# A change to a kernel

A Trainium2 kernel in Tile. Each change is traced through the code before it is run; then its result is given, and at the end why.

## The inputs

From the reference program:

~~~python
D_MODEL = 1024
BATCH = 1
SEQ = 1024
DEPTH = 1
DEC_BATCH = 8
DEC_SEQ = 8
PAST_LEN = 8192
PAGE_SIZE = 128
N_MEM = 256
D_A = 384
D_B = 384
N_XHEADS = 4
XHEAD_DIM = 64
D_X = N_XHEADS * XHEAD_DIM
D_MIX = D_A + D_B + D_X
CONV_A = 3
CONV_B = 31
SPLIT_SIZES = (D_A, D_A, D_A, D_A, D_B, D_B, D_B, D_X, D_X)
D_IN = 4 * D_A + 3 * D_B + 2 * D_X
EPS = 1e-6
kernel_name = "hybrid_shortconv_conformer_memxattn_step"
_first_inputs = setup_inputs
_narrow_inputs = setup_inputs
~~~

The reference program's inputs, by name, type and shape:

~~~text
x_prompt: float32 [1, 1024, 1024]
x_sample: float32 [8, 8, 1024]
state_conv_a: float32 [1, 8, 2, 384]
state_conv_b: float32 [1, 8, 30, 384]
cache_mem_k: float32 [1, 8, 256, 4, 64]
cache_mem_v: float32 [1, 8, 256, 4, 64]
mem_prompt: float32 [1, 256, 1024]
g_norm: float32 [1, 1024]
w_in: float32 [1, 1024, 3200]
w_conv_a: float32 [1, 3, 384]
b_conv_a: float32 [1, 384]
w_conv_b: float32 [1, 31, 384]
b_conv_b: float32 [1, 384]
ln_g: float32 [1, 384]
ln_b: float32 [1, 384]
w_out: float32 [1, 1024, 1024]
g_mem: float32 [1, 1024]
w_mem_k: float32 [1, 1024, 256]
w_mem_v: float32 [1, 1024, 256]
g_final: float32 [1024]
~~~

## The kernel

This version passes the check below.

~~~python
from collections import deque
from contextlib import ExitStack
import concourse.bass as bass
import concourse.tile as tile
from concourse import mybir
from concourse._compat import with_exitstack
from concourse.masks import make_identity
F32 = mybir.dt.float32
F32R = mybir.dt.float32r
AF = mybir.ActivationFunctionType
ALU = mybir.AluOpType
AX = mybir.AxisListType
D = 1024
KT = 8
SEQ = 1024
NB = 8
NS = 64
NT = SEQ + NS
NMEM = 256
EPS = 1e-6
SCALE = 0.125
NBIG = 45
A0, A1, A2, A3, A4, A5 = 2, 9, 5, 3, 3, 1
S0, S1, S2, S3 = 4, 7, 6, 2
L0, L1, L2 = 1, 3, 2
T1, T2, T3 = 2, 2, 3
TAPPRI = 100
WARM = 8
HEAD = [(0, 256), (256, 384), (640, 448)]
REST = [(0, 384), (384, 384), (768, 320)]
NHEAD = 4
RAW = 640
@with_exitstack
def hybrid_trunk_kernel(
    ctx: ExitStack,
    tc: tile.TileContext,
    x_prompt, x_sample, state_conv_a, state_conv_b, cache_mem_k, cache_mem_v, mem_prompt,
    g_norm, w_in, w_conv_a, b_conv_a, w_conv_b, b_conv_b, ln_g, ln_b, w_out, g_mem,
    w_mem_k, w_mem_v, g_final,
    y_prompt, y_sample, nca_p, ncb_p, nmk, nmv, nca_s, ncb_s,
):
    nc = tc.nc
    S, G, T = nc.scalar, nc.gpsimd, nc.tensor
    last_v = [None]
    class Vector:
        def __getattr__(self, op):
            f = getattr(nc.vector, op)
            def call(*a, **k):
                r = f(*a, **k)
                last_v[0] = r.ins
                return r
            return call
    V = Vector()
    cst = ctx.enter_context(tc.tile_pool(name="cst", bufs=1))
    sml = ctx.enter_context(tc.tile_pool(name="sml", bufs=3))
    big = ctx.enter_context(tc.tile_pool(name="big", bufs=NBIG))
    mmp = ctx.enter_context(tc.tile_pool(name="mmp", bufs=4, space=bass.MemoryType.PSUM))
    sdp = ctx.enter_context(tc.tile_pool(name="sdp", bufs=4, space=bass.MemoryType.PSUM))
    uid = [0]
    def nm(s):
        uid[0] += 1
        return f"{s}_{uid[0]}"
    def B(s, dt=F32, cols=NT):
        return big.tile([128, cols], dt, tag="b", name=nm(s))
    def SD():
        return sdp.tile([128, 512], F32, tag="s", name=nm("sd"))
    def MM():
        return mmp.tile([128, 512], F32, tag="m", name=nm("mm"))
    def SM(s, cols):
        return sml.tile([128, cols], F32, tag=f"{s}{cols}", name=nm(s))
    pe_t, dve_t = [0.0], [0.0]
    steps, taps = deque(), deque()
    def mm(out, lhsT, rhs, start, stop, cost):
        T.matmul(out, lhsT, rhs, start=start, stop=stop)
        pe_t[0] += cost
    def mm3(out, lhs, rhs, n, first, last):
        mm(out, lhs[0], rhs[0], first, last, max(n / 2.4, 107))
    def tr(out, in_, n):
        T.transpose(out, in_, ident[:n, :n])
        pe_t[0] += 107
    def dv(ns):
        dve_t[0] += ns
    def run_taps(n):
        if not taps:
            return
        anchor = last_v[0]
        with tc.issue_after(anchor), tc.high_priority(offset=-TAPPRI):
            for _ in range(min(n, len(taps))):
                taps.popleft()()
    def taps_per(n):
        return 3 if n < NHEAD else T1 if n < 11 else T2 if n < 13 else T3
    def side():
        if steps:
            f = steps.popleft()
            if f is not None:
                f()
    def mk(f, *a):
        return lambda: f(*a)
    def flush_steps():
        while steps:
            side()
    epst = cst.tile([128, 1], F32, name="epst")
    warm = cst.tile([128, 1], F32, name="warm")
    ident = cst.tile([128, 128], F32, name="ident")
    identr = cst.tile([128, 128], F32R, name="identr")
    graw = cst.tile([8, 128], F32, name="graw")
    gT = cst.tile([128, 16], F32, name="gT")
    prm = [cst.tile([128, 54], F32, name=f"prm{j}") for j in range(3)]
    u_s = [cst.tile([128, 334], F32, name=f"us{j}") for j in range(3)]
    s_s = [cst.tile([128, 82], F32, name=f"ss{j}") for j in range(3)]
    qblk = cst.tile([128, 2, NB, 32], F32, name="qblk")
    gf = [None]
    def rstd_chain(ss, n, mean_n, rows=128):
        y = SM("y", n)
        S.activation(y[:rows], ss, AF.Sqrt, bias=epst[:rows], scale=1.0 / mean_n)
        v = SM("v", n)
        V.tensor_scalar(v[:rows], ss, 1.0 / mean_n, EPS, ALU.mult, ALU.add)
        y0 = SM("y0", n)
        V.reciprocal(y0[:rows], y[:rows])
        t = SM("t", n)
        V.tensor_tensor(t[:rows], y0[:rows], v[:rows], ALU.mult)
        t2 = SM("t2", n)
        V.tensor_tensor(t2[:rows], t[:rows], y0[:rows], ALU.mult)
        t3 = SM("t3", n)
        V.tensor_scalar(t3[:rows], t2[:rows], -0.5, 1.5, ALU.mult, ALU.add)
        dv(800)
        return y0, t3
    hh = [None] * KT
    hl = [None] * KT
    xt = [None] * 9
    xrows = [128] * 8 + [64]
    xcols = [i * 128 for i in range(9)]
    groups = [[0, 1], [2, 3, 4], [5, 6, 7, 8]]
    def x_src(i):
        return x_prompt[0, i * 128:(i + 1) * 128, :] if i < 8 else x_sample.rearrange("b t d -> (b t) d")
    def x_load(i):
        xt[i] = xt[i] or B("x", cols=D)
        if xrows[i] < 128:
            G.memset(xt[i][xrows[i]:], 0.0)
        nc.sync.dma_start(xt[i][:xrows[i]], x_src(i))
    class Norm:
        def __init__(self, ts, rows):
            self.ts, self.rows, self.n = ts, rows, len(ts)
            self.ss = SM("ss", self.n)
            if min(rows) < 128:
                G.memset(self.ss, 1.0)
        def square(self, i):
            r = self.rows[i]
            junk = B("junk", cols=D)
            S.activation(junk[:r], self.ts[i][:r], AF.Square, accum_out=self.ss[:r, i:i + 1])
        def square_v(self, i):
            junk = B("junk", cols=D)
            V.tensor_tensor_reduce(
                junk, self.ts[i], self.ts[i], 1.0, 0.0, ALU.mult, ALU.add, self.ss[:, i:i + 1]
            )
            dv(1130)
        def chain(self):
            self.y0, self.t3 = rstd_chain(self.ss, self.n, D)
        def factor(self):
            self.f = SM("f", self.n)
            V.tensor_tensor(self.f, self.y0, self.t3, ALU.mult)
        def scale_act(self, i):
            r, t = self.rows[i], self.ts[i]
            S.activation(t[:r], t[:r], AF.Copy, scale=self.f[:r, i:i + 1])
        def scale(self, i, eng=None):
            r, t = self.rows[i], self.ts[i]
            (eng or V).tensor_scalar(t[:r], t[:r], self.y0[:r, i:i + 1], self.t3[:r, i:i + 1], ALU.mult, ALU.mult)
            if eng is None:
                dv(660)
    def x_half(i, h, q):
        if h == 0:
            xt[i] = B("x", cols=D)
        q.dma_start(xt[i][:, h * 512:h * 512 + 512], x_src(i)[:, h * 512:h * 512 + 512])
    def rescale(k):
        a, b = hh[k][:, :RAW], hl[k][:, :RAW]
        t = B("t", cols=RAW)
        V.tensor_tensor(t, a.bitcast(F32), b.bitcast(F32), ALU.add)
        V.tensor_tensor(t, t, rrow[0], ALU.mult)
        S.copy(a, t)
        V.tensor_sub(b, t, a.bitcast(F32))
        dv(1900)
    def gm_T():
        ps = SD()
        T.transpose(ps[:, 0:8], graw, ident[:8, :8])
        V.tensor_copy(gT[:, 8:16], ps[:, 0:8])
    def x_T(c, k):
        x_ev(c, k, x_tr(c, k))
    def x_tr(c, k):
        off, n = HEAD[c]
        ps = SD()
        for i in groups[c]:
            o = xcols[i] - off
            tr(ps[:, o:o + 128], xt[i][:, k * 128:(k + 1) * 128], 128)
        return ps
    def x_ev(c, k, ps):
        x_ev_hi(c, k, ps)
        x_ev_lo(c, k, ps)
    def x_ev_hi(c, k, ps):
        off, n = HEAD[c]
        S.activation(hh[k][:, off:off + n], ps[:, :n], AF.Copy, scale=gT[:, k:k + 1])
    def x_ev_lo(c, k, ps):
        off, n = HEAD[c]
        V.scalar_tensor_tensor(
            hl[k][:, off:off + n], ps[:, :n], gT[:, k:k + 1],
            hh[k][:, off:off + n].bitcast(F32), ALU.mult, ALU.subtract,
        )
        dv(n / 0.96 + 130)
    order = (
        [("a", 0, 12), ("a", 1, 13), ("a", 2, 14), ("g", 0, 15)]
        + [("cg", 0, 3), ("v", 0, 6), ("bg", 0, 0), ("g", 1, 16), ("g", 2, 17)]
        + [("q", 0, 21), ("q", 1, 22)]
        + [(t, j, b + j) for j in (1, 2) for t, b in (("cg", 3), ("v", 6), ("bg", 0))]
        + [("zA", j, 9 + j) for j in range(3)]
        + [("zX", j, 23 + j) for j in range(2)]
        + [("zB", j, 18 + j) for j in range(3)]
    )
    NCT = len(order)
    raw, whi, wlo = {}, {}, {}
    hrw, hwh, hwl = [None] * 4, [None] * 4, [None] * 4
    def hsl(k):
        return slice((k % 2) * 512, (k % 2) * 512 + 512)
    def hw_load(k, q=nc.sync):
        if k % 2 == 0:
            hrw[k // 2] = B("wr", cols=D)
        c0 = order[0][2] * 128
        q.dma_start(hrw[k // 2][:, hsl(k)], w_in[0, k * 128:(k + 1) * 128, c0:c0 + 512])
    def hw_hi(k, copy):
        if k % 2 == 0:
            hwh[k // 2] = B("wh", F32R, D)
            hwl[k // 2] = B("wl", F32R, D)
        c0 = (k % 2) * 512
        for a in (range(c0, c0 + 512, 256) if k == 0 else ()):
            copy(hwh[0][:, a:a + 256], hrw[0][:, a:a + 256])
        if k:
            copy(hwh[k // 2][:, hsl(k)], hrw[k // 2][:, hsl(k)])
    def hw_lo(k):
        V.tensor_sub(hwl[k // 2][:, hsl(k)], hrw[k // 2][:, hsl(k)], hwh[k // 2][:, hsl(k)].bitcast(F32))
        dv(602)
    def w_block(n, k, lo):
        if n < NHEAD:
            o = (k % 2) * 512 + n * 128
            return (hwl if lo else hwh)[k // 2][:, o:o + 128]
        return (wlo if lo else whi)[n][:, k * 128:(k + 1) * 128]
    def w_load(n):
        if n >= NCT:
            return
        c0 = order[n][2] * 128
        raw[n] = B("wr", cols=D)
        nc.sync.dma_start(
            raw[n].rearrange("p (k c) -> p k c", k=KT),
            w_in[0, :, c0:c0 + 128].rearrange("(k p) c -> p k c", p=128),
        )
    def split(dst_hi, dst_lo, src, a, b):
        S.copy(dst_hi[:, a:b], src[:, a:b])
        V.tensor_sub(dst_lo[:, a:b], src[:, a:b], dst_hi[:, a:b].bitcast(F32))
        dv((b - a) / 0.96 + 69)
    def w_hi(n, copy):
        whi[n] = B("wh", F32R, D)
        wlo[n] = B("wl", F32R, D)
        for a in (0, 512):
            copy(whi[n][:, a:a + 512], raw[n][:, a:a + 512])
    def w_lo(n):
        for a in (0, 512):
            V.tensor_sub(wlo[n][:, a:a + 512], raw[n][:, a:a + 512], whi[n][:, a:a + 512].bitcast(F32))
            dv(602)
    def w_split(n, half):
        if n >= NCT:
            return
        if half == 0:
            whi[n] = B("wh", F32R, D)
            wlo[n] = B("wl", F32R, D)
        split(whi[n], wlo[n], raw[n], half * 512, half * 512 + 512)
    u_p = [None] * 3
    accB = [None] * 3
    W31, WA, BB, BA, LG, LB = 16, 47, 50, 51, 52, 53
    def tb(ap):
        return ap.rearrange("p (b t) -> p t b", b=NB)
    def queue_taps(j):
        w = prm[j][:, W31:W31 + 31]
        def tap(k):
            if k == 0:
                accB[j] = B("accB")
            acc = accB[j][:, :SEQ]
            src = u_p[j][:, k:k + SEQ]
            if k == 0:
                V.tensor_scalar(acc, src, w[:, 0:1], prm[j][:, BB:BB + 1], ALU.mult, ALU.add)
            else:
                V.scalar_tensor_tensor(acc, src, w[:, k:k + 1], acc, ALU.mult, ALU.add)
            dv(1200)
        reds = []
        def products(k0, nk):
            pr = B("prod", cols=D)
            p3 = pr[:, :nk * NS].rearrange("p (k i) -> p k i", i=NS)
            for k in range(nk):
                src = u_s[j][:, (k0 + k) * NB:(k0 + k) * NB + NS]
                S.activation(p3[:, k, :], src, AF.Copy, scale=w[:, k0 + k:k0 + k + 1])
            r = sml.tile([128, NS], F32, tag="red", name=nm("red"), bufs=2)
            V.reduce_sum(r, pr[:, :nk * NS].rearrange("p (k i) -> p i k", i=NS), axis=AX.X)
            dv(1000)
            reds.append(r)
        def total():
            V.scalar_tensor_tensor(
                tb(accB[j][:, SEQ:]), reds[0].rearrange("p (t b) -> p t b", b=NB), prm[j][:, BB:BB + 1],
                reds[1].rearrange("p (t b) -> p t b", b=NB), ALU.add, ALU.add,
            )
            dv(200)
        for k in range(31):
            taps.append(mk(tap, k))
            if k == 10:
                taps.append(mk(products, 0, 16))
            if k == 20:
                taps.append(mk(products, 16, 15))
        taps.append(total)
    sig = [None] * 3
    s_p = [None] * 3
    cgt = [None]
    tA = [None] * 3
    Q = [None] * 4
    aO = [None] * 2
    mh, ml = [None] * KT, [None] * KT
    ms = [None]
    def chunks(n):
        return HEAD if n < NHEAD else REST
    def pieces(ch):
        off, n = ch
        np_ = min(off + n, SEQ) - off
        return off, n, np_, n - np_
    rawc, rrow = [False], [None]
    def take(dst, ps, off, n):
        if rawc[0]:
            V.tensor_tensor(dst, ps[:, :n], rrow[0][:, off:off + n], ALU.mult)
            dv(n / 0.96 + 70)
        else:
            S.copy(dst, ps[:, :n])
    def us_new(j):
        return u_s[j][:, 240:304].rearrange("p (t b) -> p t b", b=NB)
    def ev_a(c, ps, j):
        off, n, p, s = pieces(c)
        if c[0] == 0:
            u_p[j] = B("u")
            G.memset(u_p[j][:, 0:30], 0.0)
        take(u_p[j][:, 30 + off:30 + off + p], ps, off, p)
        if s:
            S.copy(us_new(j), tb(ps[:, p:n]))
    def ev_g(c, ps, j):
        off, n, p, s = pieces(c)
        if c[0] == 0:
            sig[j] = B("sig")
        if j == 0:
            take(sig[j][:, off:off + n], ps, off, n)
            if s:
                S.activation(sig[0], sig[0], AF.Sigmoid)
                V.tensor_tensor(u_p[0][:, 30:30 + SEQ], u_p[0][:, 30:30 + SEQ], sig[0][:, :SEQ], ALU.mult)
                dv(1140)
        else:
            S.activation(sig[j][:, off:off + n], ps[:, :n], AF.Sigmoid)
            u = u_p[j][:, 30 + off:30 + off + p]
            V.tensor_tensor(u, u, sig[j][:, off:off + p], ALU.mult)
            dv(p / 0.96 + 70)
        if s:
            V.tensor_tensor(us_new(j), us_new(j), tb(sig[j][:, SEQ:NT]), ALU.mult)
            V.tensor_copy(u_s[j][:, 304:334], u_p[j][:, SEQ:SEQ + 30])
            dv(250)
            queue_taps(j)
    def ev_q(c, ps, j):
        off, n, p, s = pieces(c)
        if c[0] == 0:
            for i in range(2):
                Q[2 * j + i] = B("Q", F32R, SEQ)
        qs = [(Q[2 * j + i], slice(64 * i, 64 * i + 64), slice(64 - 64 * i, 128 - 64 * i)) for i in range(2)]
        for i, (q, a, b) in enumerate(qs):
            S.copy(q[a, off:off + p], ps[a, :p])
            if s:
                h = 2 * j + i
                S.copy(qblk[a, j, :, h * 8:h * 8 + 8], ps[a, p:n].rearrange("p (b t) -> p b t", b=NB))
        for q, a, b in qs:
            V.tensor_sub(q[b, off:off + p], ps[a, :p], q[a, off:off + p].bitcast(F32))
            dv(p / 0.96 + 70)
    def ev_cg(c, ps, j):
        off, n, _, _ = pieces(c)
        if cgt[0] is None or (c[0] == 0 and j):
            cgt[0] = B("cg")
        take(cgt[0][:, off:off + n], ps, off, n)
    def ev_v(c, ps, j):
        off, n, p, s = pieces(c)
        if c[0] == 0:
            s_p[j] = B("s")
            G.memset(s_p[j][:, 0:2], 0.0)
        V.tensor_tensor(s_p[j][:, 2 + off:2 + off + p], ps[:, :p], cgt[0][:, off:off + p], ALU.mult)
        dv(p / 0.96 + 70)
        if s:
            V.tensor_tensor(
                s_s[j][:, 16:80].rearrange("p (t b) -> p t b", b=NB),
                tb(ps[:, p:n]), tb(cgt[0][:, SEQ:NT]), ALU.mult,
            )
            V.tensor_copy(s_s[j][:, 80:82], s_p[j][:, SEQ:SEQ + 2])
            conv_a(j)
    def conv_a(j):
        if True:
            tA[j] = B("tA")
            ws = [prm[j][:, WA + k:WA + k + 1] for k in range(3)]
            b = prm[j][:, BA:BA + 1]
            o, os_ = tA[j][:, :SEQ], tb(tA[j][:, SEQ:])
            def ssl(k):
                return s_s[j][:, k * NB:k * NB + NS].rearrange("p (t b) -> p t b", b=NB)
            V.tensor_scalar(o, s_p[j][:, 0:SEQ], ws[0], b, ALU.mult, ALU.add)
            V.tensor_scalar(os_, ssl(0), ws[0], b, ALU.mult, ALU.add)
            for k in (1, 2):
                V.scalar_tensor_tensor(o, s_p[j][:, k:k + SEQ], ws[k], o, ALU.mult, ALU.add)
                V.scalar_tensor_tensor(os_, ssl(k), ws[k], os_, ALU.mult, ALU.add)
            dv(4000)
    def ev_bg(c, ps, j):
        off, n, _, _ = pieces(c)
        V.tensor_tensor(tA[j][:, off:off + n], ps[:, :n], tA[j][:, off:off + n], ALU.mult)
        dv(n / 0.96 + 70)
    sz = [None]
    def ev_z(c, ps, kk, src):
        off, n, p, s = pieces(c)
        if c[0] == 0:
            sz[0] = B("sz")
            mh[kk] = B("mh", F32R, SEQ)
            ml[kk] = B("ml", F32R, SEQ)
        m = src[:, off:off + n]
        S.activation(sz[0][:, off:off + n], ps[:, :n], AF.Silu)
        V.tensor_tensor(m, sz[0][:, off:off + n], m, ALU.mult)
        S.copy(mh[kk][:, off:off + p], m[:, :p])
        V.tensor_sub(ml[kk][:, off:off + p], m[:, :p], mh[kk][:, off:off + p].bitcast(F32))
        dv(2 * n / 0.96 + 140)
        if s:
            hi = ms[0][:, kk * 128:kk * 128 + 64]
            lo = ms[0][:, kk * 128 + 64:kk * 128 + 128]
            S.copy(hi, m[:, p:n])
            V.tensor_sub(lo, m[:, p:n], hi.bitcast(F32))
            dv(140)
    def evac(n, c, ps):
        kind, j, _ = order[n]
        c = chunks(n)[c]
        rawc[0] = n < NHEAD and c[0] < RAW
        if kind == "zA":
            ev_z(c, ps, j, tA[j])
        elif kind == "zB":
            ev_z(c, ps, 3 + j, accB[j])
        elif kind == "zX":
            ev_z(c, ps, 6 + j, aO[j])
        else:
            {"g": ev_g, "a": ev_a, "q": ev_q, "cg": ev_cg, "v": ev_v, "bg": ev_bg}[kind](c, ps, j)
    def pass_k(n, c, ps, p, k, last=2):
        off, N = chunks(n)[c]
        h = hl if p == 2 else hh
        mm(
            ps[:, :N], w_block(n, k, p == 1), h[k][:, off:off + N],
            p == 0 and k == 0, p == last and k == KT - 1, N / 2.4,
        )
    def pass_(n, c, ps, p):
        for k in range(KT):
            pass_k(n, c, ps, p, k)
            if k in (3, 7):
                side()
    def proj(n, c):
        ps = MM()
        for p in range(3):
            pass_(n, c, ps, p)
        evac(n, c, ps)
        run_taps(taps_per(n))
    stb = [None] * 2
    prw = [None]
    def load_params():
        q = nc.sync
        prow = prw[0] = B("prow", cols=384)
        G.memset(prow, 0.0)
        q.dma_start(prow[0:16, :], state_conv_a[0].rearrange("b p c -> (b p) c"))
        q.dma_start(prow[W31:W31 + 31, :], w_conv_b[0])
        q.dma_start(prow[WA:WA + 3, :], w_conv_a[0])
        q.dma_start(prow[BB:BB + 1, :], b_conv_b)
        q.dma_start(prow[BA:BA + 1, :], b_conv_a)
        q.dma_start(prow[LG:LG + 1, :], ln_g)
        q.dma_start(prow[LB:LB + 1, :], ln_b)
        for h in range(2):
            stb[h] = B("stb", cols=384)
            G.memset(stb[h][96:128], 0.0)
            q.dma_start(stb[h][:120], state_conv_b[0, 4 * h:4 * h + 4].rearrange("b p c -> (b p) c"))
        G.memset(qblk, 0.0)
    def params_T(j):
        ps = SD()
        cs = slice(j * 128, j * 128 + 128)
        tr(ps[:, 0:128], prw[0][:, cs], 128)
        tr(ps[:, 128:256], stb[0][:, cs], 128)
        tr(ps[:, 256:384], stb[1][:, cs], 128)
        V.tensor_copy(prm[j], ps[:, 0:54])
        V.tensor_copy(
            s_s[j][:, 0:16].rearrange("p (t b) -> p b t", b=NB),
            ps[:, 0:16].rearrange("p (b t) -> p b t", b=NB),
        )
        for h in range(2):
            V.tensor_copy(
                u_s[j][:, 0:240].rearrange("p (t b) -> p b t", b=NB)[:, 4 * h:4 * h + 4],
                ps[:, 128 + 128 * h:248 + 128 * h].rearrange("p (b t) -> p b t", b=4),
            )
        dv(700)
    mt = [None] * 2
    mT = {}
    wm = {}
    kv = [None]
    kvv = [None]
    KH, KL = [None], [None]
    def mem_load():
        for i in range(2):
            mt[i] = B("mem", cols=D)
            nc.sync.dma_start(mt[i], mem_prompt[0, i * 128:(i + 1) * 128, :])
    def mem_norm():
        n = Norm(mt, [128, 128])
        for i in range(2):
            n.square(i)
        n.chain()
        for i in range(2):
            n.scale(i)
    def mem_T(k2):
        if k2 == 0:
            for s in ("h0", "h1", "l0", "l1"):
                mT[s] = B("mT", F32R, D)
        ps = SD()
        for a in range(2):
            k = 2 * k2 + a
            for i in range(2):
                tr(ps[:, a * 256 + i * 128:a * 256 + i * 128 + 128], mt[i][:, k * 128:(k + 1) * 128], 128)
        for a in range(2):
            k = 2 * k2 + a
            hi = mT[f"h{k // 4}"][:, (k % 4) * 256:(k % 4) * 256 + 256]
            lo = mT[f"l{k // 4}"][:, (k % 4) * 256:(k % 4) * 256 + 256]
            p = ps[:, a * 256:a * 256 + 256]
            S.activation(hi, p, AF.Copy, scale=gT[:, 8 + k:9 + k])
            V.scalar_tensor_tensor(lo, p, gT[:, 8 + k:9 + k], hi.bitcast(F32), ALU.mult, ALU.subtract)
            dv(400)
    def wm_load(q):
        wm["r", q] = B("wmr", cols=D)
        r = wm["r", q].rearrange("p (a c) -> p a c", a=2)
        nc.sync.dma_start(r[:, :, 0:256], w_mem_k[0, q * 256:q * 256 + 256, :].rearrange("(a p) c -> p a c", p=128))
        nc.sync.dma_start(r[:, :, 256:512], w_mem_v[0, q * 256:q * 256 + 256, :].rearrange("(a p) c -> p a c", p=128))
    def wm_split(q, half):
        if half == 0:
            wm["h", q] = B("wmh", F32R, D)
            wm["l", q] = B("wml", F32R, D)
        split(wm["h", q], wm["l", q], wm["r", q], half * 512, half * 512 + 512)
    kvps = [None] * 2
    def kv_mm(q, i):
        if q == 0:
            kvps[i] = SD()
        for a in range(2):
            k = 2 * q + a
            for wk, hk in (("h", "h"), ("l", "h"), ("h", "l")):
                mm(
                    kvps[i], mT[f"{hk}{k // 4}"][:, (k % 4) * 256 + i * 128:(k % 4) * 256 + i * 128 + 128],
                    wm[wk, q][:, a * 512:a * 512 + 512],
                    k == 0 and wk == "h" and hk == "h", k == KT - 1 and hk == "l", 216,
                )
    def kv_ev(i):
        if i == 0:
            kv[0] = B("kv", cols=D)
            kvv[0] = B("kd", cols=D)
        S.copy(kv[0][:, i * 512:i * 512 + 512], kvps[i])
        for r in range(2):
            V.tensor_copy(
                kvv[0][:, i * 512:i * 512 + 512].rearrange("p (h r d) -> p h r d", h=4, r=2)[:, :, r, :],
                kvps[i][:, 0:256].rearrange("p (h d) -> p h d", h=4),
            )
        dv(700)
        nc.sync.dma_start(nmk[0, 0, i * 128:i * 128 + 128].rearrange("m h d -> m (h d)"), kv[0][:, i * 512:i * 512 + 256])
        nc.sync.dma_start(nmv[0, 0, i * 128:i * 128 + 128].rearrange("m h d -> m (h d)"), kv[0][:, i * 512 + 256:i * 512 + 512])
    def k_T(hp):
        if hp == 0:
            KH[0] = B("KH", F32R, D)
            KL[0] = B("KL", F32R, D)
        ps = SD()
        for a in range(2):
            for i in range(2):
                h = 2 * hp + a
                tr(ps[:, a * 256 + i * 128:a * 256 + i * 128 + 128], kvv[0][:, i * 512 + h * 128:i * 512 + h * 128 + 128], 128)
        sl = slice(hp * 512, hp * 512 + 512)
        S.copy(KH[0][:, sl], ps)
        V.tensor_sub(KL[0][:, sl], ps, KH[0][:, sl].bitcast(F32))
        dv(600)
    P_, PT, mx_, sm_ = {}, {}, {}, {}
    def at_scores(i):
        if i == 0:
            for p in range(2):
                aO[p] = B("aO")
        tk = slice(i * 128, i * 128 + 128)
        P_[i] = B("P", cols=D)
        mx = SM("mx", 4)
        nb = SM("nb", 4)
        sm_[i] = SM("sm", 4)
        bank = []
        for hp in range(2):
            ps = SD()
            bank.append(ps)
            for a in range(2):
                h = 2 * hp + a
                for n, kk in enumerate((KH[0], KL[0])):
                    mm(ps[:, a * 256:a * 256 + 256], Q[h][:, tk], kk[:, h * 256:h * 256 + 256], n == 0, n == 1, 109)
            V.reduce_max(mx[:, 2 * hp:2 * hp + 2], ps.rearrange("p (a b) -> p a b", a=2), axis=AX.X)
        V.tensor_scalar(nb, mx, -SCALE, None, ALU.mult)
        dv(1300)
        for h in range(4):
            S.activation(
                P_[i][:, h * 256:h * 256 + 256], bank[h // 2][:, (h % 2) * 256:(h % 2) * 256 + 256],
                AF.Exp, bias=nb[:, h:h + 1], scale=SCALE, accum_out=sm_[i][:, h:h + 1],
            )
    def at_norm(i):
        rc = SM("rc", 4)
        V.reciprocal(rc, sm_[i])
        dv(100)
        for h in range(4):
            p = P_[i][:, h * 256:h * 256 + 256]
            S.activation(p, p, AF.Copy, scale=rc[:, h:h + 1])
    def at_T(i):
        PT[i] = B("PT", cols=D)
        for q in range(2):
            ps = SD()
            for a in range(4):
                c = (q * 4 + a) * 128
                tr(ps[:, a * 128:a * 128 + 128], P_[i][:, c:c + 128], 128)
            S.copy(PT[i][:, q * 512:q * 512 + 512], ps)
    def at_pv(i):
        banks = [SD(), SD()]
        for hp in range(2):
            for t in range(4):
                for m in range(2):
                    for a in range(2):
                        h = 2 * hp + a
                        mm(
                            banks[hp][a * 64:a * 64 + 64, t * 128:t * 128 + 128],
                            kv[0][:, m * 512 + 256 + h * 64:m * 512 + 256 + h * 64 + 64],
                            PT[i + t][:, (h * 2 + m) * 128:(h * 2 + m) * 128 + 128],
                            m == 0, m == 1, 57,
                        )
        for hp in range(2):
            S.copy(aO[hp][:, i * 128:i * 128 + 512], banks[hp])
    kc, vc, KTs, Os, Pts = {}, {}, {}, {}, {}
    def c_load(g, p):
        b0 = g * 4 + 2 * p
        for d, src in ((kc, cache_mem_k), (vc, cache_mem_v)):
            d[g, p] = B("cache", cols=D)
            for i in range(2):
                nc.sync.dma_start(
                    d[g, p][:, i * 512:i * 512 + 512].rearrange("p (m c) -> p m c", m=2),
                    src[0, b0 + i].rearrange("(m p) h d -> p m (h d)", p=128),
                )
    def sa_T(g, bp, p):
        if bp == 0:
            KTs[g, p] = B("KTs", cols=D)
        ps = SD()
        for i in range(2):
            for m in range(2):
                c = (i * 2 + m)
                tr(ps[:, c * 128:c * 128 + 128], kc[g, bp][:, c * 256 + p * 128:c * 256 + p * 128 + 128], 128)
        o = KTs[g, p][:, bp * 512:bp * 512 + 512]
        S.copy(o, ps)
    def sa_scores():
        banks = [SD(), SD()]
        for g in range(2):
            for p in range(2):
                for b in range(4):
                    mm(
                        banks[g][b * 32:b * 32 + 32, 0:256], qblk[:, p, g * 4 + b, :],
                        KTs[g, p][:, b * 256:b * 256 + 256], p == 0, p == 1, 55,
                    )
        for g in range(2):
            ps = banks[g]
            mx, nb = SM("mx", 1), SM("nb", 1)
            P_["s", g] = B("Ps", cols=256)
            sm_["s", g] = SM("sm", 1)
            V.reduce_max(mx, ps[:, 0:256], axis=AX.X)
            V.tensor_scalar(nb, mx, -SCALE, None, ALU.mult)
            S.activation(P_["s", g], ps[:, 0:256], AF.Exp, bias=nb, scale=SCALE, accum_out=sm_["s", g])
            dv(500)
    def sa_norm(g):
        rc = SM("rc", 1)
        V.reciprocal(rc, sm_["s", g])
        V.tensor_scalar(P_["s", g], P_["s", g], rc, None, ALU.mult)
        dv(400)
    def sa_pT(g):
        ps = SD()
        for m in range(2):
            tr(ps[:, m * 128:m * 128 + 128], P_["s", g][:, m * 128:m * 128 + 128], 128)
        Pts[g] = B("Pts", cols=256)
        V.tensor_copy(Pts[g], ps[:, 0:256])
        dv(330)
    def sa_pv():
        banks = [SD(), SD()]
        for g in range(2):
            for m in range(2):
                for b in range(4):
                    mm(
                        banks[g][b * 32:b * 32 + 32, 0:256],
                        Pts[g][:, m * 128 + b * 32:m * 128 + b * 32 + 32],
                        vc[g, b // 2][:, (b % 2) * 512 + m * 256:(b % 2) * 512 + m * 256 + 256],
                        m == 0, m == 1, 55,
                    )
        for g in range(2):
            Os[g] = B("Os", cols=256)
            S.copy(Os[g], banks[g][:, 0:256])
    def sa_out(g):
        ps = SD()
        for p in range(2):
            tr(ps[:, p * 128:p * 128 + 128], Os[g][:, p * 128:p * 128 + 128], 128)
        for p in range(2):
            for i in range(2):
                h = 2 * p + i
                r = slice(i * 64, i * 64 + 64)
                V.tensor_copy(
                    aO[p][r, SEQ + g * 32:SEQ + g * 32 + 32].rearrange("p (b t) -> p b t", b=4),
                    ps[r, p * 128:p * 128 + 128].rearrange("p (b h t) -> p b h t", b=4, h=4)[:, :, h, :],
                )
        dv(500)
    def st_out():
        tb_ = B("ncb", cols=384)
        ta = B("nca", cols=384)
        ps = SD()
        for j in range(3):
            T.transpose(ps[:, j * 128:j * 128 + 128], u_s[j][:, 206:334], ident)
        pe_t[0] += 321
        S.copy(tb_, ps[:, :384])
        ps = SD()
        for j in range(3):
            T.transpose(ps[:18, j * 128:j * 128 + 128], s_s[j][:, 64:82], ident)
        pe_t[0] += 321
        S.copy(ta[:18], ps[:18, :384])
        for t in range(8):
            nc.sync.dma_start(ncb_s[0, :, 22 + t, :], tb_[34 + t * 8:34 + t * 8 + 8])
        nc.sync.dma_start(ncb_s[0, :, 0:22, :], state_conv_b[0, :, 8:30, :])
        nc.sync.dma_start(ncb_p[0, 0], tb_[98:128])
        for t in range(2):
            nc.sync.dma_start(nca_s[0, :, t, :], ta[t * 8:t * 8 + 8])
        nc.sync.dma_start(nca_p[0, 0], ta[16:18])
    lnx = {}
    lst = {}
    lncols = [i * 128 for i in range(8)] + [NT - 128]
    def ln_in(i):
        if i == 0:
            for s in ("sum", "sq"):
                lst[s] = SM(f"ln{s}", 9)
                G.memset(lst[s], 0.0)
        if i % 2 == 0:
            lnx[i // 2] = B("lnx", cols=768)
        ps = SD()
        for j in range(3):
            T.transpose(ps[:, j * 128:j * 128 + 128], accB[j][:, lncols[i]:lncols[i] + 128], ident)
        pe_t[0] += 321
        S.activation(
            lnx[i // 2][:, (i % 2) * 384:(i % 2) * 384 + 384], ps[:, :384], AF.Copy,
            accum_out=lst["sum"][:, i:i + 1],
        )
    def ln_mean():
        lst["nmu"] = SM("lnnmu", 9)
        V.tensor_scalar(lst["nmu"], lst["sum"], -1.0 / 384, None, ALU.mult)
        dv(100)
    def ln_sq(i):
        t = lnx[i // 2][:, (i % 2) * 384:(i % 2) * 384 + 384]
        junk = SD()
        S.activation(junk[:, :384], t, AF.Square, bias=lst["nmu"][:, i:i + 1], accum_out=lst["sq"][:, i:i + 1])
    def ln_rstd():
        y0, t3 = rstd_chain(lst["sq"], 9, 384)
        lst["r"] = SM("lnr", 9)
        V.tensor_tensor(lst["r"], y0, t3, ALU.mult)
    def ln_scale(i):
        t = lnx[i // 2][:, (i % 2) * 384:(i % 2) * 384 + 384]
        V.tensor_scalar(t, t, lst["nmu"][:, i:i + 1], lst["r"][:, i:i + 1], ALU.add, ALU.mult)
        dv(330)
    def ln_out(j, g):
        ps = SD()
        for n, i in enumerate(((0, 1, 2, 3), (4, 5, 6, 7), (8,))[g]):
            o = (i % 2) * 384 + j * 128
            tr(ps[:, n * 128:n * 128 + 128], lnx[i // 2][:, o:o + 128], 128)
        src = ps if g < 2 else ps[:, 64:128]
        n = 512 if g < 2 else NS
        S.activation(
            accB[j][:, g * 512:g * 512 + n], src, AF.Silu,
            bias=prm[j][:, LB:LB + 1], scale=prm[j][:, LG:LG + 1],
        )
    worder = [0, 1, 2, 6, 7, 3, 4, 5]
    wo_r, wo_h, wo_l = {}, {}, {}
    def wo_load(k):
        wo_r[k] = B("wor", cols=D)
        nc.sync.dma_start(wo_r[k], w_out[0, k * 128:(k + 1) * 128, :])
    def wo_split(k, half):
        if half == 0:
            wo_h[k] = B("woh", F32R, D)
            wo_l[k] = B("wol", F32R, D)
        split(wo_h[k], wo_l[k], wo_r[k], half * 512, half * 512 + 512)
    def out_tile(i, hook=None):
        sample = i == 8
        rows = 64 if sample else 128
        xr = xres[i]
        banks = [MM(), MM()]
        for n, k in enumerate(worder):
            if hook:
                hook(n)
            for f in range(2):
                cs = slice(f * 512, f * 512 + 512)
                if sample:
                    st = ms[0][:, k * 128:k * 128 + 128]
                    mm(banks[f], st, wo_h[k][:, cs], n == 0, False, 216)
                    mm(banks[f], st, wo_l[k][:, cs], False, n == KT - 1, 216)
                else:
                    out_mm(banks[f], i, n, k, cs, n == KT - 1)
        ss = SM("oss", 2)
        for f in range(2):
            cs = slice(f * 512, f * 512 + 512)
            if sample:
                t = B("half", cols=512)
                S.copy(t[:64], banks[f][64:128])
                V.tensor_tensor(xr[:64, cs], xr[:64, cs], t[:64], ALU.add)
            V.tensor_tensor(xr[:rows, cs], banks[f][:rows], xr[:rows, cs], ALU.add)
            junk = SD()
            S.activation(junk[:rows], xr[:rows, cs], AF.Square, accum_out=ss[:rows, f:f + 1])
        s1 = SM("os1", 1)
        V.tensor_tensor(s1[:rows], ss[:rows, 0:1], ss[:rows, 1:2], ALU.add)
        y0, t3 = rstd_chain(s1[:rows], 1, D, rows)
        dst = y_sample.rearrange("b t d -> (b t) d") if sample else y_prompt[0, i * 128:i * 128 + 128, :]
        r = SM("r", 1)
        V.tensor_tensor(r[:rows], y0[:rows], t3[:rows], ALU.mult)
        V.scalar_tensor_tensor(xr[:rows], xr[:rows], r[:rows], gf[0][:rows, :D], ALU.mult, ALU.mult)
        nc.sync.dma_start(dst, xr[:rows])
    def out_mm(bank, i, n, k, cs, last):
        w = cs.stop - cs.start
        a, b = mh[k][:, i * 128:i * 128 + 128], ml[k][:, i * 128:i * 128 + 128]
        mm(bank[:, :w], a, wo_h[k][:, cs], n == 0, False, w / 2.4)
        mm(bank[:, :w], b, wo_h[k][:, cs], False, False, w / 2.4)
        mm(bank[:, :w], a, wo_l[k][:, cs], False, last, w / 2.4)
    def out_last(i):
        xr = xres[i]
        yg = B("yg", cols=D)
        ss = SM("oss", 3)
        pre = SM("opre", 1)
        parts = [slice(0, 512), slice(512, 768), slice(768, 1024)]
        rh, rl = B("rh", F32R, 256), B("rl", F32R, 256)
        S.copy(identr, ident)
        split(rh, rl, xr[:, parts[2]], 0, 256)
        for f, cs in enumerate(parts):
            w = cs.stop - cs.start
            bank = MM()
            if f == 2:
                mm(bank[:, :w], identr, rh, True, False, w / 2.4)
                mm(bank[:, :w], identr, rl, False, False, w / 2.4)
            for n, k in enumerate(worder):
                out_mm(bank, i, n + (f == 2), k, cs, n == KT - 1)
            res = bank[:, :w] if f == 2 else xr[:, cs]
            if f < 2:
                V.tensor_tensor(res, bank[:, :w], res, ALU.add)
            junk = SD()
            S.activation(junk[:, :w], res, AF.Square, accum_out=ss[:, f:f + 1])
            if f == 1:
                V.tensor_tensor(pre, ss[:, 0:1], ss[:, 1:2], ALU.add)
                V.tensor_scalar(pre, pre, 1.0 / D, EPS, ALU.mult, ALU.add)
            V.scalar_tensor_tensor(yg[:, cs], res, -0.5, gf[0][:, cs], ALU.mult, ALU.mult)
        y, v, y0, t, r = (SM(n, 1) for n in ("y", "v", "y0", "t", "t3"))
        S.activation(y, ss[:, 2:3], AF.Sqrt, bias=pre, scale=1.0 / D)
        V.scalar_tensor_tensor(v, ss[:, 2:3], 1.0 / D, pre, ALU.mult, ALU.add)
        V.reciprocal(y0, y)
        V.scalar_tensor_tensor(t, y0, v, y0, ALU.mult, ALU.mult)
        V.scalar_tensor_tensor(r, t, -3.0, y0, ALU.add, ALU.mult)
        dst = y_prompt[0, i * 128:i * 128 + 128]
        for cs in (slice(0, 320), slice(320, 640)):
            V.tensor_scalar(yg[:, cs], yg[:, cs], r, None, ALU.mult)
            nc.sync.dma_start(dst[:, cs], yg[:, cs])
        cs = slice(640, 1024)
        S.activation(yg[:, cs], yg[:, cs], AF.Copy, scale=r)
        nc.scalar.dma_start(dst[:, cs], yg[:, cs])
    xres = {}
    def xres_load(i):
        xres[i] = B("xres", cols=D)
        nc.sync.dma_start(xres[i][:xrows[i]], x_src(i))
    def startup():
        V.memset(epst, EPS)
        make_identity(nc, ident)
        x_half(0, 0, nc.sync)
        nc.scalar.dma_start(graw, g_norm[0].rearrange("(k p) -> k p", p=128))
        x_half(1, 0, nc.sync)
        hw_load(0, nc.scalar)
        hw_load(1, nc.scalar)
        S.activation(warm, epst, AF.Sqrt)
        hw_load(2)
        for i in (0, 1):
            x_half(i, 1, nc.sync)
        for k in (3, 4, 5):
            hw_load(k)
        x_load(2)
        for k in (6, 7):
            hw_load(k)
        for i in range(3, 8):
            x_load(i)
        for k in range(KT):
            hh[k] = B("hh", F32R)
            hl[k] = B("hl", F32R)
        wps = MM()
        for _ in range(WARM):
            T.matmul(wps[:, :128], ident, ident, start=True, stop=True)
        xt[8] = B("x", cols=D)
        n0, n1, n2 = (Norm([xt[i] for i in g], [xrows[i] for i in g]) for g in groups)
        rrow[0] = B("rrow", cols=RAW)
        fb = B("fb", cols=RAW)
        def r_bc(norm, off):
            norm.chain()
            norm.factor()
            for i in range(norm.n):
                o = off + i * 128
                V.tensor_scalar(fb[:, o:o + 128], ident, 0.0, norm.f[:, i:i + 1], ALU.mult, ALU.add)
            dv(500)
        def r_tr(c):
            ps = SD()
            off, n = HEAD[c]
            for o in range(0, n, 128):
                tr(ps[:, o:o + 128], fb[:, off + o:off + o + 128], 128)
            return ps
        banks = [SD() for _ in range(4)]
        def x0_tr(k, i):
            tr(banks[k][:, i * 128:i * 128 + 128], xt[i][:, k * 128:(k + 1) * 128], 128)
        T.transpose(wps[:, 256:264], graw, ident[:8, :8])
        V.tensor_copy(gT[:, 0:8], wps[:, 256:264])
        for k in range(3):
            for i in (0, 1):
                x0_tr(k, i)
        acc = [MM() for _ in range(NHEAD)]
        def p(k, j):
            for n in range(NHEAD):
                pass_k(n, 0, acc[n], j, k, 1)
        def hi(k):
            x_ev_hi(0, k, banks[k])
        def lo(k):
            x_ev_lo(0, k, banks[k])
        def late(k):
            banks.append(SD())
            for i in (0, 1):
                x0_tr(k, i)
        hw_hi(0, V.tensor_copy)
        hi(0)
        hi(1)
        lo(0)
        hw_lo(0)
        p(0, 0)
        for i in (0, 1):
            x0_tr(3, i)
        hw_hi(1, S.copy)
        lo(1)
        hw_lo(1)
        p(0, 2)
        p(0, 1)
        hi(2)
        hi(3)
        lo(2)
        p(1, 0)
        hw_hi(2, S.copy)
        hw_lo(2)
        lo(3)
        p(1, 2)
        p(1, 1)
        x_load(8)
        mem_load()
        load_params()
        nc.sync.dma_start(graw, g_mem[0].rearrange("(k p) -> k p", p=128))
        w_load(NHEAD)
        late(4)
        late(5)
        p(2, 0)
        hw_hi(3, S.copy)
        hi(4)
        hi(5)
        hw_lo(3)
        lo(4)
        lo(5)
        p(2, 2)
        p(2, 1)
        late(6)
        late(7)
        p(3, 0)
        hw_hi(4, S.copy)
        hi(6)
        hi(7)
        hw_lo(4)
        lo(6)
        lo(7)
        p(3, 2)
        p(3, 1)
        n0.square(0)
        hw_hi(5, S.copy)
        hw_lo(5)
        p(4, 0)
        n0.square(1)
        p(4, 2)
        p(4, 1)
        hw_hi(6, S.copy)
        hw_lo(6)
        p(5, 0)
        hw_hi(7, S.copy)
        r_bc(n0, 0)
        hw_lo(7)
        p(5, 2)
        p(5, 1)
        t1 = [x_tr(1, 0), x_tr(1, 1)]
        p(6, 0)
        x_ev(1, 0, t1[0])
        x_ev(1, 1, t1[1])
        p(6, 2)
        p(6, 1)
        rps = r_tr(0)
        S.copy(rrow[0][:, :256], rps[:, :256])
        t1.append(x_tr(1, 2))
        x_ev_hi(1, 2, t1[2])
        for n in range(NHEAD):
            for j in (0, 2, 1):
                pass_k(n, 0, acc[n], j, KT - 1, 1)
            if n == 0:
                t1.append(x_tr(1, 3))
                x_ev_hi(1, 3, t1[3])
                n1.square(0)
            evac(n, 0, acc[n])
        x_ev_lo(1, 2, t1[2])
        x_ev_lo(1, 3, t1[3])
        acc = [MM() for _ in range(NHEAD)]
        for k in range(KT):
            if k > 3:
                x_ev(1, k, t1[k])
            for n in range(NHEAD):
                pass_k(n, 1, acc[n], 0, k)
            if k + 4 < KT:
                t1.append(x_tr(1, k + 4))
            if k in (4, 5):
                n1.square(k - 3)
        r_bc(n1, 256)
        for i in range(4):
            n2.square(i)
        n2.chain()
        n2.factor()
        n2.scale_act(0)
        n2.scale(1)
        n2.scale_act(2)
        n2.scale(3)
        for n in range(NHEAD):
            pass_(n, 1, acc[n], 1)
        rps = r_tr(1)
        V.tensor_copy(rrow[0][:, 256:RAW], rps[:, :RAW - 256])
        steps.extend([None, None])
        for k in range(KT):
            steps.append(mk(x_T, 2, k))
        for n in range(NHEAD):
            pass_(n, 1, acc[n], 2)
            evac(n, 1, acc[n])
        flush_steps()
    if True:
        with tc.manual_schedule():
            startup()
        steps.append(mk(params_T, 0))
        for k in range(KT):
            steps += [mk(rescale, k)] + [None] * (k % 2)
        w_load(NHEAD + 1)
        for h in range(2):
            steps.append(mk(w_split, NHEAD, h))
        steps.append(mem_norm)
        for j in (1, 2):
            steps += [mk(params_T, j), None]
        steps.append(gm_T)
        for n in (0, 3, 1, 2):
            proj(n, 2)
        flush_steps()
        for n in range(NHEAD, NCT):
            w_load(n + 2)
            kind, j, _ = order[n]
            if n == NHEAD:
                for q in range(2):
                    wm_load(q)
                for k in range(4):
                    steps += [mk(mem_T, k), None, None]
                for q in range(4):
                    for h in range(2):
                        steps += [mk(wm_split, q, h), None]
                    steps += [None] * 4
                    for i in range(2):
                        steps += [mk(kv_mm, q, i), None, None]
                    if q < 2:
                        steps.append(mk(wm_load, q + 2))
                steps += [mk(kv_ev, 0), mk(kv_ev, 1)] + [None] * 6 + [mk(k_T, 0), mk(k_T, 1)]
            if n == 10:
                flush_steps()
            if n == 11:
                c_load(0, 0)
                NO = [None]
                steps += NO * A0
                steps += [mk(at_scores, 0)] + NO * A1 + [mk(at_norm, 0)] + NO * A2
                for i in range(8):
                    nxt = i < 7
                    steps += ([mk(at_scores, i + 1)] if nxt else []) + NO * A3
                    steps += [mk(at_T, i)] + NO * A4
                    steps += ([mk(at_norm, i + 1)] if nxt else []) + ([mk(at_pv, i - 3)] if i % 4 == 3 else []) + NO * A5
            if n == 12:
                c_load(0, 1)
            if n == 13:
                c_load(1, 0)
            if n == 14:
                c_load(1, 1)
                for g in range(2):
                    for bp in range(2):
                        for p in range(2):
                            steps.append(mk(sa_T, g, bp, p))
                            steps.append(None)
                steps.append(sa_scores)
                steps += [None] * S0
                for g in range(2):
                    steps.append(mk(sa_norm, g))
                steps += [None] * S1
                for g in range(2):
                    steps.append(mk(sa_pT, g))
                steps += [None] * S2
                steps.append(sa_pv)
                steps += [None] * S3
                for g in range(2):
                    steps.append(mk(sa_out, g))
            if n == 17:
                ms[0] = B("ms", F32R, D)
                steps.append(st_out)
            if n == 19:
                run_taps(1000)
                for i in range(9):
                    steps += [mk(ln_in, i), None]
                steps += [ln_mean, None]
                for i in range(9):
                    steps += [mk(ln_sq, i)]
                steps += [None] * L0 + [ln_rstd] + [None] * L1
                for g in range(3):
                    for i in ((0, 1, 2, 3), (4, 5, 6, 7), (8,))[g]:
                        steps.append(mk(ln_scale, i))
                    for j in range(3):
                        steps += [None] * L2 + [mk(ln_out, j, g)]
            if n == 22:
                flush_steps()
                gf[0] = B("gf", cols=D)
                nc.sync.dma_start(gf[0], g_final.partition_broadcast(128))
                wo_load(worder[0])
                wo_load(worder[1])
                xres_load(0)
            if n == 23:
                for k in (0, 1):
                    steps += [None, mk(wo_split, worder[k], 0), None, mk(wo_split, worder[k], 1)]
                wo_load(worder[2])
            for i, c in enumerate((2, 0, 1) if n == NHEAD else (0, 1, 2)):
                proj(n, c)
                if i < 2:
                    w_split(n + 1, i)
        flush_steps()
        def hook(n):
            for m in ((2, 3) if n == 0 else (n + 3,)):
                if m < KT:
                    if worder[m] not in wo_r:
                        wo_load(worder[m])
                    wo_split(worder[m], 0)
                    wo_split(worder[m], 1)
        for m in range(3, 6):
            wo_load(worder[m])
        xres_load(1)
        seq = [0, 8, 1, 2, 3, 4, 5, 6, 7]
        xres_load(8)
        for n, i in enumerate(seq):
            if n + 2 < 9 and seq[n + 2] not in xres:
                xres_load(seq[n + 2])
            if n == 8:
                out_last(i)
            else:
                out_tile(i, hook if n == 0 else None)
_INS = [
    "x_prompt", "x_sample", "state_conv_a", "state_conv_b", "cache_mem_k", "cache_mem_v", "mem_prompt",
    "g_norm", "w_in", "w_conv_a", "b_conv_a", "w_conv_b", "b_conv_b", "ln_g", "ln_b", "w_out", "g_mem",
    "w_mem_k", "w_mem_v", "g_final",
]
_OUTS = [
    ((1, 1024, 1024), "float32"), ((8, 8, 1024), "float32"), ((1, 1, 2, 384), "float32"),
    ((1, 1, 30, 384), "float32"), ((1, 1, 256, 4, 64), "float32"), ((1, 1, 256, 4, 64), "float32"),
    ((1, 8, 2, 384), "float32"), ((1, 8, 30, 384), "float32"),
]
def kernel(**inputs):
    import numpy as _np
    import concourse.bacc as _bacc
    import concourse.tile as _tile
    from concourse import mybir as _mybir
    from concourse.bass_utils import run_bass_kernel_spmd as _run
    nc = _bacc.Bacc("TRN2", target_bir_lowering=False, num_devices=1)
    arrays, args = {}, []
    for name in _INS:
        a = _np.ascontiguousarray(inputs[name])
        arrays[f"in_{name}_dram"] = a
        args.append(nc.dram_tensor(f"in_{name}_dram", a.shape, _mybir.dt.from_np(a.dtype), kind="ExternalInput").ap())
    for i, (shape, dtype) in enumerate(_OUTS):
        dt = _mybir.dt.from_np(_np.dtype(dtype))
        args.append(nc.dram_tensor(f"out_{i}_dram", shape, dt, kind="ExternalOutput").ap())
    with _tile.TileContext(nc) as tc:
        hybrid_trunk_kernel(tc, *args)
    r = _run(nc, [arrays], core_ids=[0])
    return tuple(r.results[0][f"out_{i}_dram"] for i in range(len(_OUTS)))
~~~

## The check

Each version is built for the chip and then run in the instruction-level simulator with its race detector on. The run must end, and the outputs must be finite and agree with the reference within bounds. A version can fail by a data race, a semaphore race, a deadlock, NaN or inf, wrong values, a read of memory that it has not written, or a refusal by the build. The simulator fills memory that was never written with NaN and refuses most reads of bytes that still belong to an earlier tile. Tile gives a tile its slot at its first write; tiles of one tag take their slots in the order in which the code first writes them, while other ready work may be reordered; a deadlock over slots is found when the kernel is built.

## Change 1, to the kernel above

~~~diff
--- before.py
+++ after.py
@@ -620,21 +620,21 @@
                 c = (q * 4 + a) * 128
                 tr(ps[:, a * 128:a * 128 + 128], P_[i][:, c:c + 128], 128)
             S.copy(PT[i][:, q * 512:q * 512 + 512], ps)
-    def at_pv(i):
-        banks = [SD(), SD()]
+    def at_pv():
         for hp in range(2):
-            for t in range(4):
+            banks = [SD(), SD()]
+            for i in range(8):
                 for m in range(2):
                     for a in range(2):
                         h = 2 * hp + a
                         mm(
-                            banks[hp][a * 64:a * 64 + 64, t * 128:t * 128 + 128],
+                            banks[i // 4][a * 64:a * 64 + 64, (i % 4) * 128:(i % 4) * 128 + 128],
                             kv[0][:, m * 512 + 256 + h * 64:m * 512 + 256 + h * 64 + 64],
-                            PT[i + t][:, (h * 2 + m) * 128:(h * 2 + m) * 128 + 128],
+                            PT[i][:, (h * 2 + m) * 128:(h * 2 + m) * 128 + 128],
                             m == 0, m == 1, 57,
                         )
-        for hp in range(2):
-            S.copy(aO[hp][:, i * 128:i * 128 + 512], banks[hp])
+            for j in range(2):
+                S.copy(aO[hp][:, j * 512:j * 512 + 512], banks[j])
     kc, vc, KTs, Os, Pts = {}, {}, {}, {}, {}
     def c_load(g, p):
         b0 = g * 4 + 2 * p
@@ -1082,7 +1082,6 @@
             if n == 10:
                 flush_steps()
             if n == 11:
-                c_load(0, 0)
                 NO = [None]
                 steps += NO * A0
                 steps += [mk(at_scores, 0)] + NO * A1 + [mk(at_norm, 0)] + NO * A2
@@ -1090,12 +1089,12 @@
                     nxt = i < 7
                     steps += ([mk(at_scores, i + 1)] if nxt else []) + NO * A3
                     steps += [mk(at_T, i)] + NO * A4
-                    steps += ([mk(at_norm, i + 1)] if nxt else []) + ([mk(at_pv, i - 3)] if i % 4 == 3 else []) + NO * A5
-            if n == 12:
+                    steps += ([mk(at_norm, i + 1)] if nxt else []) + ([at_pv] if i == 7 else []) + NO * A5
+            if n == 14:
+                c_load(0, 0)
                 c_load(0, 1)
-            if n == 13:
+            if n == 15:
                 c_load(1, 0)
-            if n == 14:
                 c_load(1, 1)
                 for g in range(2):
                     for bp in range(2):
~~~

### Trace

**Step 1. Hunks in order.**
- Hunk 1: `at_pv` loses its argument. It loops `hp`, then i 0..7, with two fresh SD banks per `hp` (tag "s", 4 slots). It reads PT[0..7] and `kv`, and writes `aO[hp]` in two 512-column copies.
- Hunk 2: `c_load(0, 0)` leaves n == 11.
- Hunk 3: `at_pv` is queued once, at i == 7. `c_load(0, 0)` and `(0, 1)` move to n == 14. `(1, 0)`, `(1, 1)` and the sample-attention steps move to n == 15. Tag "b" (45 slots) is affected.

**Step 2. Indices of `at_pv`.** For i=0 the bank is 0, columns 0:128. For i=5 it is bank 1, columns 128:256. For i=7 it is bank 1, columns 384:512. The copy for j=1 fills aO columns 512:1024. The old call with i=4, t=1 read PT[5] and landed in aO columns 640:768, and the new 512+128 is the same place. Head rows `a * 64` are unchanged.

**Step 3. PSUM bits.** Does a start clear an open group? The order is m=0 a=0, m=0 a=1, m=1 a=0, m=1 a=1. The two a values write partitions 0-63 and 64-127, which are different quadrants. The Trainium skill's PSUM page says a start clears bits in one bank over the written quadrants and leaves the data. Each column group closes with m=1 before the next i starts, so finished columns keep their data. Operands are fp32 in SBUF, and each output is 64x128 inside a bank.

**Step 4. Step timing.** Each `proj` calls `side()` 6 times, so one n consumes 18 steps. From n=11: scores0 is step 3, norm0 is 13. For i<7, scores(i+1) is 10i+19, T(i) is 10i+23 and norm(i+1) is 10i+27. T(7) is 92, `at_pv` is 96 and the block ends at 97. n=14 covers 55-72, n=15 covers 73-90, n=16 covers 91-108.

**Step 5. Do the sample steps still arrive in time?** At the start of n=15, 72 of 97 are consumed, so 25 remain and the queue never ran empty. The sample steps take 43 entries, ending at 140, in n=18. `ev_z` for zX begins at n=20. `sa_T(0,0,0)` is step 98, in n=16, after all four loads. `sa_out` writes the aO sample columns before the read.

**Step 6. First write of aO.** `B("aO")` is made at scores0, but its slot comes at `S.copy(aO[hp]...)`. Before the change that was step 58, now 96. Nothing reads aO in between.

**Step 7. Slots in the passing version.** At n=14, after its last load: hh/hl 16, whi/wlo[14] 2, raw[15],[16] 2, accB 3, u_p[2] 1, tA 2, kv 1, KH/KL 2, Q 4, cache 8, PT0-3 4, P4 1 = 46. That exceeds 45 in pure program order. It passes because later ready work that needs no "b" slot (the `at_pv(0)` matmuls) can run and release PT0-3. The right test is therefore whether such work exists at each blocked first write.

**Step 8. New n=14.** At the start: 33 + cache 4 + PT 4 + P4 = 42. P5 (step 59) gives 43 and cg2 gives 44. whi[15] gives 45 and wlo[15] would be 46. Can something release? The T(4) transposes read P4 into two SD banks and need no "b" slot, so P4 goes. PT4 then waits. `w_split(15, 1)` writes only already-allocated tiles and frees raw[15]. P6 waits for whi/wlo[14], freed by `proj(14, 2)`, whose evacuation goes into the existing cg2. The `prod` tile at tap 80 then fits at 45.

**Step 9. New n=15 start.** hh/hl 16, w[15] 2, raw[16],[17] 2, accB 3, u_p 1, tA 2, kv 1, KH/KL 2, Q 4, cache 4, PT0-4 5, P5, P6, cg2 = 45. Four more cache tiles follow, so 49 would be needed. What frees four? The T(5) transposes (step 73) free P5, holding two SD banks whose copy waits for PT5. The scores(7) matmuls (step 79) take the other two SD banks, read Q, KH and KL for the last time, and need no "b" slot. That releases 6 more, leaving 38; the loads bring 42. The SD order T5, T5, s7, s7 fits exactly 4 slots, so no cycle forms.

**Step 10. Rest of n=15.** PT5 43, s_p[2] 44, whi[16] 45, and wlo[16] waits. PT5's copies have returned two SD banks while scores7 keeps two, so the T(6) transposes run and P6 goes. P7 waits for raw[16], freed by `w_split(16, 1)`. PT6 waits for w[15], freed by `proj(15, 2)`. Of the 4 MM banks n=15 needs at most 3. cg2 goes too. tA[2] comes and s_p goes.

**Step 11. n=16.** hh/hl 16, w[16] 2, raw 2, accB 3, u_p 1, tA 3, kv 1, cache 8, PT 8 = 44; P7 falls with the T(7) transposes. aO[0] makes 45. The hp=1 matmuls come before aO[1]'s copy and release eight PT tiles. `at_pv` uses 4 SD banks, two per `hp`. Afterwards the live set equals the old one.

**Step 12. Other pools.** No SBUF size changes, because "b" stays at 45 slots. The `sml` tiles are untouched. `[at_pv]` is a plain callable with no arguments, as `side()` needs. Semaphores are generated from tile accesses.

**Step 13. Weighing.** Values, bits and step order hold. The riskiest new access is the first write of the n=15 cache tiles with five PT tiles kept; the line that closes it is the scores(7) matmul `mm(ps[:, a * 256:a * 256 + 256], Q[h][:, tk], ...)`, which releases six slots without needing one. The remaining risk is a slot deadlock if the build reorders less than this requires. A pass is expected.

Verdict before the run: it passes the check (chance of passing: 72 in 100).

### Result

The version passed the check.

## Why change 1 passed

A near version deadlocked:

~~~text
DeadlockException: Deadlock detected!
Tile wh_323_2339 (needed by I-2341, InstTensorCopy from kernel.py::254) is waiting for a slot of tag 'b' of pool 'big' (bufs=45); all of that tag's slots are held by KH_210_1463, KL_211_1464, PT_263_1959, PT_278_2055, PT_296_2165, PT_308_2253, P_316_2309, Q_217_1563, Q_218_1564, Q_225_1668, Q_226_1669, accB_130_754, accB_206_1452, accB_300_2207, cache_234_1766, cache_235_1769, cache_254_1911, cache_255_1914, cache_283_2094, cache_284_2097, cache_312_2276, cache_313_2279, cg_322_2334, hh_13_125, hh_15_127, hh_17_129, hh_19_131, hh_21_133, hh_23_135, hh_25_137, hh_27_139, hl_14_126, hl_16_128, h [cut]
[cut]
~~~

From that version to this one:

~~~diff
--- before.py
+++ after.py
@@ -1083,5 +1083,4 @@
                 flush_steps()
             if n == 11:
-                c_load(0, 0)
                 NO = [None]
                 steps += NO * A0
@@ -1092,9 +1091,9 @@
                     steps += [mk(at_T, i)] + NO * A4
                     steps += ([mk(at_norm, i + 1)] if nxt else []) + ([at_pv] if i == 7 else []) + NO * A5
-            if n == 12:
+            if n == 14:
+                c_load(0, 0)
                 c_load(0, 1)
-            if n == 13:
+            if n == 15:
                 c_load(1, 0)
-            if n == 14:
                 c_load(1, 1)
                 for g in range(2):
~~~

The rule, from the task's text and the message, is that a tile takes its slot at its first write, in code order. A blocked write is saved only by ready work that needs no "b" slot.

In the near version all eight cache tiles are loaded by n == 14. `wh_323` follows `cg_322`, so it is `whi[15]`. The printed holders come to 39: 16 hh/hl (list cut), 8 cache, 4 PT, P, 4 Q, KH/KL, 3 accB, cg. Likely the cut ones are kv, two tA, u_p[2] and two raw, making 45, with `whi`/`wlo[14]` already freed. The T(4) transposes and scores(6) likely hold all four SD banks, so the T(5) transposes cannot free P_316. The `kc` tiles wait for `sa_T`, the `vc` tiles for `sa_pv`, and PT0-3 for the single `at_pv`.

Here `if n == 14:` loads only four tiles, so that point needs four fewer slots. The other four come under `if n == 15:`, with 45 live. By then T(5) and scores(7) get the SD banks. T(5) frees P5. The last reads of `Q[h][:, tk]` and `kk[...]` free four Q, KH and KL, leaving 38, or 42 with the loads. The run confirms the build; the slot sequence itself was not printed.

On a chip. No chip run of this version is shown, and a pass in the simulator leaves that open.

The trace in hindsight. The forecast was right. Steps 8 and 9 decided it. Step 8's 42 live tiles at n=14, with PT0-3 and P4 held, recount correctly. So do step 9's 45 at n=15, seven released to leave 38, and 42 after the loads. Step 4's numbers (scores(7) at 79, `at_pv` at 96) and step 5's 43 entries also hold. No step that the verdict rests on is false.

Step 11 leaves out the second `prod` tile (tap 91) and `whi`/`wlo[17]` in n=16; the eight PT tiles freed by the `at_pv` matmuls cover them. Steps 7 to 11 rested on a guess about how far the build reorders ready work, and the pass settles that for this version. The near version is the original with only `at_pv` merged, and it deadlocked, so the early `at_pv(0)` does matter to the original. Step 7 places its effect too early, though: the near version got its last cache tiles (`cache_312`, `cache_313`) without it, with P4 gone from the holders, and stopped only at `wh_323`.

To carry over. When a merged consumer keeps more tiles of a shared tag alive, count slots at each later first write, and check that slot-free ready work, with PSUM banks to run in, can release enough. Moving early loads past the last readers of other tiles can be what removes the deadlock.
